# A change to a kernel

A Trainium2 kernel in raw Bass. Each change is traced through the code before it is run; then its result is given, and at the end why.

## The inputs

From the reference program:

~~~python
D_MODEL = 1024
BATCH = 1
SEQ = 128
DEPTH = 2
DEC_BATCH = 1
DEC_SEQ = 256
PAST_LEN = 128
GRID_W = 64
A_WIDTH = D_MODEL // 4
B_WIDTH = D_MODEL // 4
C_WIDTH = D_MODEL // 2
MIX_WIDTH = A_WIDTH + B_WIDTH + C_WIDTH
N_HEADS_ATTN = 8
HEAD_DIM = C_WIDTH // N_HEADS_ATTN
POOL_WINDOWS = (2, 4, 8, 16)
N_POOL_GROUPS = 4
POOL_GROUP_C = B_WIDTH // N_POOL_GROUPS
NA_ROWS_MAX = 8
NA_COLS = 16
NA_QB = NA_COLS
NA_KB = 2 * NA_COLS
PEER_HEADS = 8
PEER_KEYS = 128
PEER_EXPERTS = PEER_KEYS * PEER_KEYS
PEER_TOPK = 16
PEER_QDIM = 256
PEER_HALF = PEER_QDIM // 2
PEER_CHUNK = 128
IN_COLS = 3 * A_WIDTH + B_WIDTH + 3 * C_WIDTH
IN_SPLITS = [A_WIDTH, 2 * A_WIDTH, 3 * A_WIDTH, 3 * A_WIDTH + B_WIDTH,
             3 * A_WIDTH + B_WIDTH + C_WIDTH, 3 * A_WIDTH + B_WIDTH + 2 * C_WIDTH]
N_MOD = 6
EPS = 1e-6
NEG_INF = -1e30
kernel_name = 'hybrid_conv_pool_natten_peer_diffusion_step'
_drawn_inputs = setup_inputs
def setup_inputs(seed: int = 0) -> dict:
    key = jax.random.key(seed)
    ks = jax.random.split(key, 21)
    nrm = jax.random.normal
    f32 = jnp.float32
    D = D_MODEL
    return {
        'x_prompt': nrm(ks[0], (BATCH, SEQ, D), f32),
        'x_sample': nrm(ks[1], (DEC_BATCH, DEC_SEQ, D), f32),
        'c': nrm(ks[2], (DEC_BATCH, D), f32),
        'cache_k': nrm(ks[3], (DEC_BATCH, DEPTH, N_HEADS_ATTN, PAST_LEN, HEAD_DIM), f32),
        'cache_v': nrm(ks[4], (DEC_BATCH, DEPTH, N_HEADS_ATTN, PAST_LEN, HEAD_DIM), f32),
        'c_ctx': nrm(ks[5], (D,), f32),
        'norm1_g': 1.0 + 0.1 * nrm(ks[6], (DEPTH, D), f32),
        'norm2_g': 1.0 + 0.1 * nrm(ks[7], (DEPTH, D), f32),
        'w_ada': nrm(ks[8], (DEPTH, D, N_MOD * D), f32) * (0.5 * D ** -0.5),
        'b_ada': 0.02 * nrm(ks[9], (DEPTH, N_MOD * D), f32),
        'w_in': nrm(ks[10], (DEPTH, D, IN_COLS), f32) * D ** -0.5,
        'conv_w': nrm(ks[11], (DEPTH, 3, A_WIDTH), f32) * 3 ** -0.5,
        'pool_w': nrm(ks[12], (DEPTH, N_POOL_GROUPS, POOL_GROUP_C, POOL_GROUP_C), f32) * POOL_GROUP_C ** -0.5,
        'pool_scale': 1.0 + 0.1 * nrm(ks[13], (DEPTH, B_WIDTH), f32),
        'rpb': 0.1 * nrm(ks[14], (DEPTH, N_HEADS_ATTN, 2 * NA_ROWS_MAX - 1, 2 * NA_COLS - 1), f32),
        'w_out': nrm(ks[15], (DEPTH, MIX_WIDTH, D), f32) * MIX_WIDTH ** -0.5,
        'peer_wq': nrm(ks[16], (DEPTH, D, PEER_HEADS * PEER_QDIM), f32) * D ** -0.5,
        'peer_subkeys': nrm(ks[17], (DEPTH, PEER_HEADS, 2, PEER_KEYS, PEER_HALF), f32) * PEER_HALF ** -0.5,
        'peer_u': nrm(ks[18], (DEPTH, PEER_EXPERTS, D), f32) * D ** -0.5,
        'peer_v': nrm(ks[19], (DEPTH, PEER_EXPERTS, D), f32) * 0.5,
        'final_g': 1.0 + 0.1 * nrm(ks[20], (D,), f32),
    }
def setup_inputs(seed=0):
    import zlib
    import numpy as np
    out = dict(_drawn_inputs(seed))
    spreads = {}
    factors = {'rpb': 7.575}
    for name, (base, spread) in spreads.items():
        noise = np.random.default_rng([zlib.crc32(name.encode()), seed]).standard_normal(out[name].shape)
        drawn = base * np.exp(spread * noise) if base else spread * noise
        out[name] = __import__('jax').numpy.asarray(drawn.astype(out[name].dtype))
    for name, factor in factors.items():
        out[name] = (out[name] * factor).astype(out[name].dtype)
    return out
~~~

## The kernel

This version passes the check below. Parts that the changes do not touch are left out, as marked.

~~~python
from contextlib import ExitStack
import numpy as np
import concourse.bass as bass
from concourse import mybir
F32 = mybir.dt.float32
F32R = mybir.dt.float32r
U32 = mybir.dt.uint32
BF16 = mybir.dt.bfloat16
ALU = mybir.AluOpType
ACT = mybir.ActivationFunctionType
AX = mybir.AxisListType
P = 128
D = 1024
KC = D // P
DEPTH = 2
TCTX, TLAT = 128, 256
T = TCTX + TLAT
TB = T // P
SEGS = ((0, TCTX), (TCTX, T))
EPS = 1e-6
WCOLS = 256
AW = D // 4
CW = D // 2
NH, HD = 8, 64
SCALE = HD ** -0.5
# ... lines 26 to 29 left out
PAD = 8
PW = T + 4 * PAD
SEG_AT = (PAD, TCTX + 3 * PAD)
# ... lines 33 to 35 left out
G = 4
NG = NB // G
NEG = -3.0e38
ROW_ADA, ROW_G1, ROW_G2, ROW_PS, ROW_CONV, ROW_FG, NROWS = 0, 48, 56, 64, 66, 72, 80
SH1, SC1, GT1, SH2, SC2, GT2 = (KC * i for i in range(6))
C_ID, C_ONE, C_IOTA, C_RCNT = 0, 128, 256, 384
NCONST = C_RCNT + 2 * T
# ... lines 43 to 51 stand in the diff
WR = 4
AR = 4
U_PER = NB // 2
V_PER = 2 * NG
SP_OUT0, SP_WQ0 = 2 * N_IN, 2 * (N_IN + N_OUT)
# ... lines 57 to 64 stand in the diff
PIECES = 8
GATE_PIECES = {0: (0, 1, 2), 1: (3, 4, 5), 2: (6, 7)}
TAIL_PIECES = {2: (3,), 3: (4,)}
ROUTE_STEPS = 16
BASE = 16512
class Signal:
    def __init__(self, nc, ctx, name, per, credit=0):
        self.sem = ctx.enter_context(nc.semaphore(name))
        self.per, self.credit = per, credit
    def at(self, l, k):
        return l * self.per + (self.credit + k)
class Chain:
    def __init__(self, eng, sig, base, per):
        self.eng, self.sem, self.base, self.per, self.n = eng, sig.sem, base, per, 0
    def then(self, ins, passed=None):
        self.n += 1
        ins.then_inc(self.sem, 1)
        self.eng.wait_ge(self.sem, self.base + self.n)
        if passed is not None:
            self.eng.sem_inc(passed.sem, 1)
    def close(self):
        assert self.n == self.per, (self.n, self.per)
def build(nc, x_t, c_t, c_rows, vecs_t, w_ada, w_mod, w_in, w_out, w_q, subkeys_t, u_t, v_t, bias_t, pool_t, ck_t, cv_t, consts,
          y_t, k_t, v_n):
    ctx = ExitStack()
    place = [BASE]
    def at(name, shape, dtype=F32, offset=None):
        size = (2 if dtype == BF16 else 4) * int(np.prod(shape[1:]))
        if offset is None:
            offset = place[0]
            place[0] += -(-size // 32) * 32
        assert offset + size <= nc.sbuf_usable_end, (name, offset + size)
        return nc.alloc_sbuf_tensor_at(name, list(shape), dtype, offset=offset)
# ... lines 98 to 102 left out
    vecs = at("vecs", [P, NROWS])
# ... lines 104 to 111 left out
    h_hi = at("h_hi", [P, KC, T], F32R)
    h_lo = at("h_lo", [P, KC, T], F32R)
    u_hi = at("u_hi", [P, 2, KC, P], F32R)
    u_lo = at("u_lo", [P, 2, KC, P], F32R)
    arena = place[0]
    branch = at("branch", [P, 6, T])
    pool_in = at("pool_in", [P, 2, PW])
    pool_s = at("pool_s", [P, 2, PW])
    pool_r = at("pool_r", [P, 2, PW])
    pool_d = at("pool_d", [P, 2, T])
    conv_u = at("conv_u", [P, 2, T])
    qT = at("qT", [P, 4, T])
    kT = at("kT", [P, 4, T])
    vN = at("vN", [P, TB, CW])
    y = at("y", [P, KC, T])
    cV = at("cV", [P, CW])
    cKT = at("cKT", [P, 4, P])
    bias = at("bias", [P, 2, NH, TLAT])
    norm_t = at("norm_t", [P, 3, T])
    pool_blk = at("pool_blk", [P, 2, P])
    mod_raw = at("mod_raw", [P, 8 * P])
    pr = at("pr", [P, 3, KEYS])
    prT = at("prT", [P, 2, 3, P])
    rcnt = at("rcnt", [P, 2, T])
    place[0] = arena
    act_h = at("act_h", [P, AR, T])
    hidden_end = place[0]
    s_sb = at("s_sb", [P, HP, NK])
    s_all = at("s_all", [P, TB - 1, HP, NK])
# ... lines 141 to 155 left out
    place[0] = hidden_end
# ... lines 157 to 167 left out
    ps = ctx.enter_context(nc.psum_tensor([P, 8, 512], F32))
# ... lines 169 to 171 left out
    ones = cst[:, C_ONE:C_ONE + P]
    iota = cst[:, C_IOTA:C_IOTA + P]
    def S(name, per, credit=0):
        return Signal(nc, ctx, name, per, credit)
# ... lines 176 to 181 left out
    vec_rdy = S("vec_rdy", 1)
    w_ld = [S(f"w_ld{i}", 16 * FILLS) for i in range(WR)]
    mix_ld = S("mix_ld", 16)
    w_used = S("w_used", W_PER[0])
    sq_rdy = S("sq_rdy", 2 * KC)
# ... lines 187 to 193 left out
    ada_evac = S("ada_evac", 2)
    ada_tr = S("ada_tr", 2)
    mods_rdy = S("mods_rdy", 2)
    mods_ch = S("mods_ch", 2)
    sh_rdy = S("sh_rdy", 3 * 4)
# ... lines 199 to 206 stand in the diff
    pad_rdy = S("pad_rdy", 1)
    poolw_ld = S("poolw_ld", 16)
# ... lines 209 to 216 stand in the diff
    nmax_rdy = S("nmax_rdy", NU)
    exp_rdy = S("exp_rdy", NU, credit=3)
    pr_rdy = S("pr_rdy", NU)
    t_mm = S("t_mm", NU)
    t_evac = S("t_evac", NU, credit=2)
    o_mm = S("o_mm", NU)
    o_evac = S("o_evac", NU, credit=1)
    xo_mm = S("xo_mm", KC)
    xo_evac = S("xo_evac", KC, credit=2)
# ... lines 226 to 251 left out
    NV = 2 * NB
# ... lines 253 to 271 left out
    block = ctx.enter_context(nc.Block())
    def seg_cols(v):
        return slice(SEGS[v][0], SEGS[v][1])
    def ada_tile(slot):
# ... lines 276 to 282 stand in the diff
    def split_source(l, M):
        return wring[:, split_tile(l, M) % WR, :, (M % 2) * P:(M % 2 + 1) * P]
    def mods_wait(eng, l, which):
        if l == 0:
            eng.wait_ge(mods_rdy.sem, which + 1)
# ... lines 288 to 308 left out
    def _(sp):
        for sig in g_st:
            sp.sem_inc(sig.sem, sig.credit)
        for sig in act_st:
            sp.sem_inc(sig.sem, sig.credit)
        sp.dma_start(cst[:], consts[:, 0:C_RCNT]).then_inc(const_ld.sem, 16)
        sp.dma_start(c_in[:], c_t).then_inc(c_ld.sem, 16)
        sp.dma_start(vec_all[:], vecs_t).then_inc(vec_ld.sem, 16)
# ... lines 317 to 328 stand in the diff
                if n < WR:
                    sp.wait_ge(vlo_rdy.sem, vlo_rdy.at(l, G * (n + 1 - WR)))
                else:
                    sp.wait_ge(w_used.sem, w_used.at(l, n + 1 - WR))
# ... lines 333 to 339 left out
            for n in range(WR):
                sp.wait_ge(w_used.sem, w_used.at(l, W_PER[l] + n + 1 - WR))
# ... lines 342 to 416 left out
        for pair in range(4):
# ... lines 418 to 422 left out
    def _(pool):
        nc.gpsimd.memset(silu_c[:], 0.0).then_inc(zero_rdy.sem, 1)
        def next_modulation():
# ... lines 426 to 451 left out
            pool.sem_inc(next_mods_rdy.sem, 1)
        for l in range(DEPTH):
            pool.wait_ge(xa_evac.sem, xa_evac.at(l, 0))
            pool.sem_inc(pool_passed.sem, 1)
            pool.dma_start(rcnt[:].rearrange("p b t -> p (b t)"), consts[:, C_RCNT:]).then_inc(mix_ld.sem, 16)
            nc.gpsimd.memset(pool_in[:], 0.0).then_inc(pad_rdy.sem, 1)
            pool.dma_start(pool_blk[:], pool_t[l]).then_inc(poolw_ld.sem, 16)
# ... lines 459 to 465 stand in the diff
            pool.wait_ge(kv_st.sem, kv_st.at(l, 32))
            pool.sem_inc(pool_passed.sem, 1)
            if l == 0:
                next_modulation()
    @block.tensor
    def _(pe):
        for sig in (gq_mm, h_mm, v_mm):
            pe.sem_inc(sig.sem, sig.credit)
        def sums(N, blocks):
            for k in blocks:
                pe.wait_ge(sq_rdy.sem, N * KC + (k + 1))
                last = nc.tensor.matmul(ps[:, 5, 0:T], ones, h[:, k], start=(k == 0), stop=(k == KC - 1))
                if k == KC - 1:
                    last.then_inc(sum_mm.sem, 1)
        pe.wait_ge(const_ld.sem, 16)
        for l in range(DEPTH):
            pe.wait_ge(silu_rdy.sem, 1)
# ... lines 483 to 486 left out
            def modulation(n, t, banks):
                tile_in(n)
                w = ada_tile(n % WR)
                cols, half = divmod(t, 2)
                out = slice((cols % 4) * P, (cols % 4 + 1) * P)
                for k in range(KC // 2):
                    for j in range(4):
                        last = nc.tensor.matmul(ps[32 * j:32 * j + 32, banks[cols // 4], out],
                                                silu_c[:, half * (KC // 2) + k], w[:, k, j * P:(j + 1) * P],
                                                start=(half == 0 and k == 0),
                                                stop=(half == 1 and k == KC // 2 - 1))
                last.then_inc(w_used.sem, 1)
            def modulation_turned(part_, banks):
                pe.wait_ge(ada_evac.sem, ada_evac.at(l, part_ + 1))
                for i, bank in enumerate(banks):
                    for k in range(4):
                        at_ = (4 * i + k) * P
                        last = nc.tensor.transpose(ps[:, bank, k * P:(k + 1) * P], mod_raw[:, at_:at_ + P], ident)
                last.then_inc(ada_tr.sem, 1)
            if l == 0:
                for n in range(N_ADA1):
                    modulation(n, n, (6,))
                modulation_turned(0, (6,))
            def columns_split(M):
                pe.wait_ge(cl_rdy.sem, cl_rdy.at(l, M + 1))
# ... lines 512 to 535 stand in the diff
                    for k in range(KC):
                        for i, (hx, w) in enumerate(((h_lo, u_hi), (h_hi, u_hi), (h_hi, u_lo))):
# ... lines 538 to 554 stand in the diff
                q = qT[rows, head // 2, q_cols]
                pe.wait_ge(exp_rdy.sem, exp_rdy.at(l, n - 2))
                bank = s_bank(n)
                if b == 0:
                    nc.tensor.matmul(ps[:, bank, 0:P], q, kT[rows, head // 2, 0:TCTX], start=True, stop=True) \
# ... lines 560 to 566 left out
            scores(0)
            scores(1)
# ... lines 569 to 578 stand in the diff
                    pe.wait_ge(t_evac.sem, t_evac.at(l, n - 1))
                    for k in range(blocks):
                        last = nc.tensor.transpose(ps[:, 2 + n % 2, k * P:(k + 1) * P],
                                                   pr[:, n % 3, k * P:(k + 1) * P], ident)
                    last.then_inc(t_mm.sem, 1)
                if n >= 1:
                    m = n - 1
                    head, b, blocks, _ = unit(m)
                    pair = slice((head // 2) * P, (head // 2 + 1) * P)
                    values = [vN[:, 0, pair]] if b == 0 else [vN[:, 1, pair], vN[:, 2, pair], cV[:, pair]]
                    pe.wait_ge(t_evac.sem, t_evac.at(l, m + 1))
                    pe.wait_ge(o_evac.sem, o_evac.at(l, m))
# ... lines 591 to 594 left out
            pe.wait_ge(o_evac.sem, o_evac.at(l, NU))
            column_blocks(SP_OUT0, KC, xo_mm, xo_evac, 1,
                          after=lambda m: sums(2 * l + 1, [m - 2] if m >= 2 else []))
# ... lines 598 to 600 left out
            def route_scores(tb):
                for n in range(4):
# ... lines 603 to 610 left out
                    if tb == TB - 1 and n % 2:
                        pe.wait_ge(sc_mm.sem, sc_mm.at(l, 4 * tb + n + 1))
                        pe.sem_inc(w_used.sem, 1)
# ... lines 614 to 646 left out
            def unit_step(i, n, last_units):
# ... lines 648 to 650 left out
                pe.wait_ge(vlo_rdy.sem, M + (1 + vlo_rdy.credit))
# ... lines 652 to 655 left out
                for tb in range(TB):
                    cols = slice(tb * P, (tb + 1) * P)
# ... lines 658 to 664 left out
            pe.sem_inc(pe_passed.sem, 1)
# ... lines 666 to 675 left out
        sums(2 * DEPTH, range(KC))
    @block.scalar
    def _(act):
        for sig in (pj_evac, exp_rdy, t_evac, o_evac, pq_evac, s_next, gq_evac, gelu_rdy):
            act.sem_inc(sig.sem, sig.credit)
        def squares(x_in, l, rise, blocks=range(KC)):
            for k in blocks:
                act.wait_ge(x_in.sem, x_in.at(l, rise + k + 1))
                nc.scalar.activation(h[:, k], x[:, k], ACT.Square).then_inc(sq_rdy.sem, 1)
        def root(N):
            act.wait_ge(var_rdy.sem, N + 1)
            nc.scalar.activation(norm_t[:, 1], norm_t[:, 0], ACT.Sqrt).then_inc(std_rdy.sem, 1)
        def high(l, i, src, pair):
            blocks = slice(2 * pair, 2 * pair + 2)
            nc.scalar.copy(h_hi[:, blocks], src[:, blocks]).then_inc(sh_rdy.sem, 1)
        def columns_high(l, M):
            n = split_tile(l, M)
            act.wait_ge(w_ld[n % WR].sem, w_ld[n % WR].at(l, 16 * (n // WR + 1)))
            nc.scalar.copy(u_hi[:, M % 2], split_source(l, M)).then_inc(ch_rdy.sem, 1)
        def norm(N, l, which):
            if which is not None:
                mods_wait(act, l, which)
            for pair in range(4):
                k = 2 * pair
                act.wait_ge(xn_rdy.sem, N * 4 + (pair + 1))
                if which is None:
                    last = nc.scalar.activation(h[:, k], h[:, k], ACT.Copy, scale=vecs[:, ROW_FG + k:ROW_FG + k + 1])
                else:
                    shift = (SH1, SH2)[which]
                    for v in range(2):
                        last = nc.scalar.activation(h[:, k, seg_cols(v)], h[:, k, seg_cols(v)], ACT.Identity,
                                                    scale=gs[l][:, which, k, v:v + 1],
                                                    bias=mods[l][:, shift + k, v:v + 1])
                last.then_inc(h_rdy.sem, 1)
                if which is not None:
                    act.wait_ge(h_rdy.sem, N * 4 + (pair + 1))
                    act.wait_ge(hv_rdy.sem, N * 4 + (pair + 1))
# ... lines 713 to 717 left out
        for l in range(DEPTH):
# ... lines 719 to 721 left out
            nc.scalar.copy(vecs[:], vec_all[:, l]).then_inc(vec_rdy.sem, 1)
            root(2 * l)
            if l == 0:
                act.wait_ge(w_used.sem, w_used.at(l, N_ADA1))
                nc.scalar.copy(mod_raw[:, 0:4 * P], ps[:, 6]).then_inc(ada_evac.sem, 1)
# ... lines 727 to 775 stand in the diff
                    act.wait_ge(t_mm.sem, t_mm.at(l, m + 1))
                    if m >= 2:
                        act.wait_ge(o_mm.sem, o_mm.at(l, m - 1))
                    nc.scalar.copy(prT[:, m % 2].rearrange("p k q -> p (k q)")[:, 0:cols],
                                   ps[:, 2 + m % 2, 0:cols]).then_inc(t_evac.sem, 1)
                if n >= 2:
                    m = n - 2
                    head, _, _, q_cols = unit(m)
                    rows = slice((head % 2) * HD, (head % 2 + 1) * HD)
# ... lines 785 to 793 stand in the diff
                squares(xo_evac, l, 0, (m,))
            root(2 * l + 1)
            norm(2 * l + 1, l, 1)
            act.wait_ge(kv_st.sem, kv_st.at(l, 32))
            for m in range(HP):
                act.wait_ge(pq_mm.sem, pq_mm.at(l, m + 1))
                nc.scalar.copy(pq[:, m], ps[:, m % 2, 0:T]).then_inc(pq_evac.sem, 1)
                if m < HP - 2:
                    columns_high(l, SP_WQ0 + 2 + m)
            for tb in range(TB):
                to = s_sb if tb == 0 else s_all[:, tb - 1]
# ... lines 805 to 808 left out
            def hidden_step(jb, s, split=True, gelu=True):
                J = l * NB + (jb * 8 + s)
                if gelu:
                    p = (s - 1) % AR
                    act.wait_ge(h_mm.sem, J + h_mm.credit)
# ... lines 814 to 816 left out
                if split:
# ... lines 818 to 820 left out
                    act.wait_ge(h_mm.sem, J + h_mm.credit)
# ... lines 822 to 825 left out
            def last_gelu(jb):
                act.wait_ge(h_mm.sem, l * NB + (jb * 8 + h_mm.credit))
                act.wait_ge(act_st[AR - 1].sem, act_st[AR - 1].at(l, 0) + (jb * (8 // AR) - 1) * 16)
                nc.scalar.activation(act_h[:, AR - 1], ps[:, 7, 0:T], ACT.Gelu_apprx_tanh).then_inc(gelu_rdy.sem, 1)
# ... lines 830 to 886 left out
    def _(dve):
        for sig in (xo_evac, vlo_rdy, xa_evac):
            dve.sem_inc(sig.sem, sig.credit)
        V = nc.vector
        def norm(N, which, before=None):
# ... lines 892 to 932 left out
        for l in range(DEPTH):
            def modulation(which, banks, scale, gain):
                dve.wait_ge(ada_tr.sem, ada_tr.at(l, which + 1))
                dve.wait_ge(vec_rdy.sem, vec_rdy.at(l, 1))
                ch = Chain(dve, mods_ch, mods_ch.at(l, which), 1)
                for i, bank in enumerate(banks):
                    rows = slice(16 * (which + i), 16 * (which + i + 1))
                    last = V.tensor_tensor(mods[0][:, rows], ps[:, bank].rearrange("p (j v) -> p j v", v=32)[:, :, 0:2],
                                           vecs[:, rows].unsqueeze(2).to_broadcast([P, 16, 2]), ALU.add)
                ch.then(last)
                ch.close()
                V.scalar_tensor_tensor(gs[0][:, which], mods[0][:, scale:scale + KC], 1.0,
                                       vecs[:, gain:gain + KC].unsqueeze(2).to_broadcast([P, KC, 2]),
# ... lines 946 to 952 stand in the diff
                dve.wait_ge(ch_rdy.sem, ch_rdy.at(l, M + 1))
                V.tensor_tensor(u_lo[:, M % 2], split_source(l, M), u_hi[:, M % 2].bitcast(F32), ALU.subtract) \
                    .then_inc(cl_rdy.sem, 1)
            def ahead():
                if l == 0:
                    modulation(0, (6,), SC1, ROW_G1)
                columns_low(0)
                columns_low(1)
# ... lines 961 to 1018 stand in the diff
                    head, b, _, _ = unit(n)
                    keys = P if b == 0 else KEYS
                    dve.wait_ge(s_mm.sem, s_mm.at(l, n + 1))
# ... lines 1022 to 1037 stand in the diff
                    dve.wait_ge(exp_rdy.sem, exp_rdy.at(l, m + 1))
# ... lines 1039 to 1045 stand in the diff
                add_gated(l, GT1, k % 2, k, xo_evac)
                columns_low(SP_OUT0 + 2 + k)
            norm(2 * l + 1, 1)
            for pair in range(4):
# ... lines 1050 to 1061 left out
            with dve.Fori(0, TB) as tb:
# ... lines 1063 to 1066 left out
                dve.sem_inc(dve_passed.sem, 1)
# ... lines 1068 to 1268 left out
def column_tiles(w, n):
    return w.reshape(DEPTH, KC, P, -1, n).transpose(0, 3, 2, 1, 4).reshape(DEPTH, -1, P, KC * n)
def laid_out(x_prompt, x_sample, c, cache_k, cache_v, c_ctx, norm1_g, norm2_g, w_ada, b_ada, w_in, conv_w, pool_w,
             pool_scale, rpb, w_out, peer_wq, peer_subkeys, peer_u, peer_v, final_g):
    x_t = np.concatenate([x_prompt[0], x_sample[0]]).T.reshape(KC, P, T).transpose(1, 0, 2)
    c_t = np.stack([c_ctx, c[0]]).reshape(2, KC, P).transpose(2, 0, 1)
    rows = [np.concatenate([b_ada[l], norm1_g[l], norm2_g[l], pool_scale[l], conv_w[l].reshape(-1), final_g])
            for l in range(DEPTH)]
    vecs_t = np.stack(rows).reshape(DEPTH, NROWS, P).transpose(2, 0, 1)
    ada = w_ada[0].reshape(2, KC // 2, P, 12, 512).transpose(3, 0, 2, 1, 4).reshape(24, P, -1)
    mod = w_ada[1].reshape(D, N_MOD, 2, P).transpose(1, 3, 2, 0).reshape(N_MOD, P, -1)
    c_rows = np.stack([c_ctx, c[0]]).reshape(1, 2 * D)
# ... lines 1281 to 1284 left out
    for g in range(4):
        half = slice((g % 2) * 64, (g % 2) * 64 + 64)
# ... lines 1287 to 1293 stand in the diff
OUTS = [("y_t", (P, KC, T)), ("k_t", (DEPTH, P, 4, TCTX)), ("v_n", (DEPTH, TCTX, CW))]
def kernel(**inputs):
# ... lines 1296 to 1315 left out
~~~

## The check

Each version is built for the chip and then run in the instruction-level simulator with its race detector on. The run must end, and the outputs must be finite and agree with the reference within bounds. A version can fail by a data race, a semaphore race, a deadlock, NaN or inf, wrong values, a read of memory that it has not written, or a refusal by the build. The simulator fills memory that was never written with NaN and refuses most reads of bytes that still belong to an earlier tile.

## Change 1, to the kernel above

~~~diff
--- before.py
+++ after.py
@@ -43,9 +43,17 @@
 N_ADA1, N_ADA2, N_IN, N_OUT, N_WQ = 8, 16, 10, 4, 8
 N_MOD = 24
 MOD_UNIT = 32
-W_IN0 = (N_ADA1, 0)
-W_ADA2 = (W_IN0[0] + N_IN, None)
-W_OUT0 = (W_ADA2[0] + N_ADA2, N_IN)
+IN_TILES = (4, 5, 6, 7, 8, 9, 3, 0, 1, 2)
+FILL = (6, 7, 0, 1, 4, 5, 2, 3)
+N_QK, N_V = 8, 2 * TB
+N_FIRST = N_QK + N_V
+SP_FILL = N_QK + 4
+ADA_BEHIND = (3, 3, 3, 3, 2, 2, 0, 0, 0, 0)
+W_IN = (tuple(N_ADA1 + i + sum(ADA_BEHIND[:i]) for i in range(N_IN)), tuple(range(N_IN)))
+W_ADA2 = tuple(W_IN[0][i] + 1 + a for i in range(N_IN) for a in range(ADA_BEHIND[i]))
+ADA_AFTER = {1: (0, 1, 2), 3: (3, 4, 5), 5: (6, 7, 8), 7: (9, 10, 11), 8: (12,), 9: (13,), 11: (14,), 12: (15,)}
+PAIRS = ((0, 1, 2, 3), (2, 1, 0, 3), (0, 1, 2, 3))
+W_OUT0 = (N_ADA1 + N_IN + N_ADA2, N_IN)
 W_WQ0 = tuple(n + N_OUT for n in W_OUT0)
 W_SK0 = tuple(n + N_WQ for n in W_WQ0)
 W_PER = tuple(n + 2 for n in W_SK0)
@@ -57,8 +65,6 @@
 N_SPLIT = SP_WQ0 + 2 * N_WQ
 assert all(n % WR == 0 for n in W_PER) and U_PER % WR == 0 and V_PER % WR == 0
 FILLS = (W_PER[0] + U_PER + V_PER) // WR
-ADA_TURN = 18
-OUT_AHEAD = 21
 TOPK_STEPS, GATE_STEPS = 24, 16
 TB_TURNS = (TOPK_STEPS + GATE_STEPS) // 8
 EXP_STEP = 16
@@ -199,8 +205,8 @@
     sl_rdy = S("sl_rdy", 3 * 4)
     ch_rdy = S("ch_rdy", N_SPLIT)
     cl_rdy = S("cl_rdy", N_SPLIT)
-    pj_mm = S("pj_mm", 22)
-    pj_evac = S("pj_evac", 22, credit=2)
+    pj_mm = S("pj_mm", N_FIRST + KC)
+    pj_evac = S("pj_evac", N_FIRST + KC, credit=2)
     kv_st = S("kv_st", 32)
     cache_ld = S("cache_ld", 32)
     bias_ld = S("bias_ld", 16)
@@ -209,8 +215,9 @@
     conv_ch = S("conv_ch", 4)
     pool_ch = S("pool_ch", 6)
     pd_rdy = S("pd_rdy", 1)
-    pool_mm = S("pool_mm", 1)
-    branch_rdy = S("branch_rdy", 1)
+    pool_mm = S("pool_mm", 2)
+    pool_evac = S("pool_evac", 2)
+    branch_rdy = S("branch_rdy", 2)
     NU = 3 * NH
     s_mm = S("s_mm", NU)
     att_ch = S("att_ch", 2 * NU)
@@ -276,7 +283,7 @@
         return wring[:, slot].rearrange("p k n -> p (k n)").rearrange("p (k n) -> p k n", k=KC // 2)
     def split_tile(l, M):
         if M < SP_OUT0:
-            return W_IN0[l] + M // 2
+            return W_IN[l][M // 2]
         if M < SP_WQ0:
             return W_OUT0[l] + (M - SP_OUT0) // 2
         return W_WQ0[l] + (M - SP_WQ0) // 2
@@ -317,12 +324,16 @@
         sp.dma_start(x[:], x_t).then_inc(x_ld.sem, 16)
         for l in range(DEPTH):
             for n in range(W_PER[l]):
-                for first, count, ada in ((0, N_ADA1, 0), (W_ADA2[0], N_ADA2, N_ADA1)):
-                    if l == 0 and first <= n < first + count:
-                        tile = w_ada[n - first + ada]
-                for first, count, src in ((W_IN0[l], N_IN, w_in), (W_OUT0[l], N_OUT, w_out), (W_WQ0[l], N_WQ, w_q)):
-                    if first <= n < first + count:
-                        tile = src[l, n - first]
+                if l == 0 and n < N_ADA1:
+                    tile = w_ada[n]
+                elif l == 0 and n in W_ADA2:
+                    tile = w_ada[N_ADA1 + W_ADA2.index(n)]
+                elif n in W_IN[l]:
+                    tile = w_in[l, W_IN[l].index(n)]
+                elif n < W_WQ0[l]:
+                    tile = w_out[l, n - W_OUT0[l]]
+                elif n < W_SK0[l]:
+                    tile = w_q[l, n - W_WQ0[l]]
                 dst = wring[:, n % WR].rearrange("p k n -> p (k n)")
                 if n >= W_SK0[l]:
                     tile, dst = subkeys_t[l, n - W_SK0[l]], dst[:, 0:8 * P]
@@ -459,7 +470,7 @@
             pool.dma_start(bias[:].rearrange("p a h k -> p (a h k)"), bias_t[l]).then_inc(bias_ld.sem, 16)
             pool.dma_start(cKT[:].rearrange("p k m -> p (k m)"), ck_t[l]).then_inc(cache_ld.sem, 16)
             pool.dma_start(cV[:], cv_t[l]).then_inc(cache_ld.sem, 16)
-            pool.wait_ge(pj_evac.sem, pj_evac.at(l, 22))
+            pool.wait_ge(pj_evac.sem, pj_evac.at(l, N_FIRST))
             pool.sem_inc(pool_passed.sem, 1)
             pool.dma_start(v_n[l], vN[:, 0]).then_inc(kv_st.sem, 16)
             pool.dma_start(k_t[l], kT[:, :, 0:TCTX]).then_inc(kv_st.sem, 16)
@@ -512,24 +523,28 @@
                 if M % 2:
                     pe.sem_inc(w_used.sem, 1)
             def column_blocks(first, count, mm, evac, moving, after=None):
+                order = [2 * pair + b for pair in PAIRS[moving] for b in range(2)]
                 for m in range(count):
                     columns_split(first + m)
                     pe.wait_ge(evac.sem, evac.at(l, m - 1))
-                    for k in range(KC):
-                        if m == 0 and k % 2 == 0:
-                            pe.wait_ge(sl_rdy.sem, sl_rdy.at(l, 4 * moving + k // 2 + 1))
+                    for i, k in enumerate(order):
+                        if m == 0 and i % 2 == 0:
+                            pe.wait_ge(sl_rdy.sem, sl_rdy.at(l, 4 * moving + i // 2 + 1))
                         for n, (w, hx) in enumerate(((u_hi, h_lo), (u_hi, h_hi), (u_lo, h_hi))):
                             last = nc.tensor.matmul(ps[:, m % 2, 0:T], w[:, m % 2, k], hx[:, k],
-                                                    start=(k == 0 and n == 0), stop=(k == KC - 1 and n == 2))
+                                                    start=(i == 0 and n == 0), stop=(i == KC - 1 and n == 2))
                     last.then_inc(mm.sem, 1)
                     if after is not None:
                         after(m)
-            column_blocks(0, 16, pj_mm, pj_evac, 0)
+            def ada_after(block):
+                for t in ADA_AFTER.get(block, ()) if l == 0 else ():
+                    modulation(W_ADA2[t], t, (4, 7))
+            column_blocks(0, N_QK, pj_mm, pj_evac, 0, after=ada_after)
             for n in range(2):
-                columns_split(16 + 2 * n)
-                columns_split(17 + 2 * n)
+                columns_split(N_QK + 2 * n)
+                columns_split(N_QK + 1 + 2 * n)
                 for tb in range(TB):
-                    m = 16 + n * TB + tb
+                    m = N_QK + n * TB + tb
                     cols = slice(tb * P, (tb + 1) * P)
                     out = ps[:, m % 2, 0:WCOLS].rearrange("p (b n) -> p b n", b=2)
                     pe.wait_ge(pj_evac.sem, pj_evac.at(l, m - 1))
@@ -538,17 +553,29 @@
                             last = nc.tensor.matmul(out, hx[:, k, cols], w[:, :, k],
                                                     start=(k == 0 and i == 0), stop=(k == KC - 1 and i == 2))
                     last.then_inc(pj_mm.sem, 1)
+                    ada_after(m)
             if l == 0:
                 pe.wait_ge(mods_rdy.sem, 1)
             pe.wait_ge(poolw_ld.sem, poolw_ld.at(l, 16))
-            pe.wait_ge(vec_rdy.sem, vec_rdy.at(l, 1))
-            pe.wait_ge(pd_rdy.sem, pd_rdy.at(l, 1))
-            for b, bank in enumerate((4, 7)):
-                last = nc.tensor.matmul(ps[:, bank, 0:T], pool_blk[:, b], pool_d[:, b], start=True, stop=True)
-            last.then_inc(pool_mm.sem, 1)
-            pe.wait_ge(pj_evac.sem, pj_evac.at(l, 22))
+            pe.wait_ge(pj_evac.sem, pj_evac.at(l, N_FIRST))
             pe.wait_ge(cache_ld.sem, cache_ld.at(l, 32))
-            pe.wait_ge(branch_rdy.sem, branch_rdy.at(l, 1))
+            def fill(j, third):
+                if third == 0:
+                    columns_split(SP_FILL + j)
+                    pe.wait_ge(pj_evac.sem, pj_evac.at(l, N_FIRST + j - 1))
+                    if j >= 6:
+                        pe.wait_ge(pool_evac.sem, pool_evac.at(l, j - 5))
+                for k in ((0, 1, 2), (3, 4, 5), (6, 7))[third]:
+                    for n, (w, hx) in enumerate(((u_hi, h_lo), (u_hi, h_hi), (u_lo, h_hi))):
+                        last = nc.tensor.matmul(ps[:, (4, 7)[j % 2], 0:T], w[:, j % 2, k], hx[:, k],
+                                                start=(k == 0 and n == 0), stop=(k == KC - 1 and n == 2))
+                if third == 2:
+                    last.then_inc(pj_mm.sem, 1)
+            def pool_mix(b):
+                pe.wait_ge(pd_rdy.sem, pd_rdy.at(l, 1))
+                pe.wait_ge(pj_evac.sem, pj_evac.at(l, N_FIRST + 5 + b))
+                nc.tensor.matmul(ps[:, (4, 7)[b], 0:T], pool_blk[:, b], pool_d[:, b], start=True, stop=True) \
+                    .then_inc(pool_mm.sem, 1)
             def scores(n):
                 head, b, _, q_cols = unit(n)
                 rows = slice((head % 2) * HD, (head % 2 + 1) * HD)
@@ -569,10 +596,14 @@
             for n in range(NU + 1):
                 if n + 2 < NU:
                     scores(n + 2)
-                if l == 0 and n < N_ADA2:
-                    modulation(W_ADA2[0] + n, n, (4, 7))
-                if l == 0 and n == ADA_TURN:
+                if l == 0 and n == 0:
                     modulation_turned(1, (4, 7))
+                if l == 0 and n == 1:
+                    pe.wait_ge(mods_rdy.sem, 2)
+                if n >= 1:
+                    fill(*divmod(n - 1, 3))
+                if n in (17, 20):
+                    pool_mix((17, 20).index(n))
                 if n < NU:
                     head, b, blocks, _ = unit(n)
                     pe.wait_ge(pr_rdy.sem, pr_rdy.at(l, n + 1))
@@ -727,49 +758,47 @@
             columns_high(l, 0)
             columns_high(l, 1)
             norm(2 * l, l, 0)
-            for m in range(22):
+            for m in range(N_FIRST):
                 act.wait_ge(pj_mm.sem, pj_mm.at(l, m + 1))
                 src = ps[:, m % 2, 0:T]
+                if m < 4:
+                    last = nc.scalar.activation(qT[:, m], src, ACT.Copy, scale=SCALE)
+                elif m < N_QK:
+                    last = nc.scalar.copy(kT[:, m - 4], src)
+                else:
+                    n, tb = divmod(m - N_QK, TB)
+                    last = nc.scalar.copy(vN[:, tb, n * WCOLS:(n + 1) * WCOLS], ps[:, m % 2, 0:WCOLS])
+                last.then_inc(pj_evac.sem, 1)
+                if m < N_QK:
+                    columns_high(l, m + 2)
+                if m in (N_QK + TB - 1, N_FIRST - 1):
+                    M = SP_FILL - 2 if m < N_FIRST - 1 else SP_FILL
+                    columns_high(l, M)
+                    columns_high(l, M + 1)
+            def fill_evac(j):
+                act.wait_ge(pj_mm.sem, pj_mm.at(l, N_FIRST + j + 1))
+                m, src = FILL[j], ps[:, (4, 7)[j % 2], 0:T]
                 if m < 6:
                     last = nc.scalar.copy(branch[:, m], src)
-                elif m < 8:
+                else:
                     if m == 6:
                         act.wait_ge(pad_rdy.sem, pad_rdy.at(l, 1))
                     for v in range(2):
                         w = SEGS[v][1] - SEGS[v][0]
                         last = nc.scalar.copy(pool_in[:, m - 6, SEG_AT[v]:SEG_AT[v] + w], src[:, seg_cols(v)])
-                elif m < 12:
-                    last = nc.scalar.activation(qT[:, m - 8], src, ACT.Copy, scale=SCALE)
-                elif m < 16:
-                    last = nc.scalar.copy(kT[:, m - 12], src)
-                else:
-                    n, tb = divmod(m - 16, TB)
-                    last = nc.scalar.copy(vN[:, tb, n * WCOLS:(n + 1) * WCOLS], ps[:, m % 2, 0:WCOLS])
                 last.then_inc(pj_evac.sem, 1)
-                if m < 16:
-                    columns_high(l, m + 2)
-                if m == 18:
-                    columns_high(l, 18)
-                    columns_high(l, 19)
+            if l == 0:
+                act.wait_ge(w_used.sem, w_used.at(l, W_ADA2[-1] + 1))
+                for i, bank in enumerate((4, 7)):
+                    last = nc.scalar.copy(mod_raw[:, i * 4 * P:(i + 1) * 4 * P], ps[:, bank])
+                last.then_inc(ada_evac.sem, 1)
             for n in range(NU + 2):
-                if n == 0:
-                    act.wait_ge(branch_rdy.sem, branch_rdy.at(l, 1))
-                    high(l, 1, y, 0)
-                    high(l, 1, y, 1)
-                if n == OUT_AHEAD:
-                    columns_high(l, SP_OUT0)
-                    columns_high(l, SP_OUT0 + 1)
                 if n < NU:
                     keys = P if unit(n)[1] == 0 else KEYS
                     act.wait_ge(nmax_rdy.sem, nmax_rdy.at(l, n + 1))
                     nc.scalar.activation(pr[:, n % 3, 0:keys], ps[:, s_bank(n), 0:keys], ACT.Exp,
                                          bias=stat[:, n % 3, 1:2], accum_out=stat[:, n % 3, 2:3]) \
                         .then_inc(exp_rdy.sem, 1)
-                if l == 0 and n == ADA_TURN:
-                    act.wait_ge(w_used.sem, w_used.at(l, W_ADA2[0] + N_ADA2))
-                    for i, bank in enumerate((4, 7)):
-                        last = nc.scalar.copy(mod_raw[:, i * 4 * P:(i + 1) * 4 * P], ps[:, bank])
-                    last.then_inc(ada_evac.sem, 1)
                 if 1 <= n <= NU:
                     m = n - 1
                     cols = unit(m)[2] * P
@@ -785,9 +814,23 @@
                     act.wait_ge(o_mm.sem, o_mm.at(l, m + 1))
                     nc.scalar.copy(y[rows, 4 + head // 2, q_cols], ps[rows, 5, 0:P]) \
                         .then_inc(o_evac.sem, 1)
-                if n in (NU // 2 + 1, NU + 1):
+                if n >= 3 and n % 3 == 0:
+                    fill_evac(n // 3 - 1)
+                if n >= 5 and n % 3 == 2 and n // 3 <= 6:
+                    columns_high(l, SP_FILL + 1 + n // 3)
+                if n == NU // 2 + 1:
                     act.wait_ge(o_evac.sem, o_evac.at(l, n - 1))
-                    high(l, 1, y, 2 if n < NU else 3)
+                    high(l, 1, y, 2)
+                if n == NU - 2:
+                    columns_high(l, SP_OUT0)
+                    act.wait_ge(branch_rdy.sem, branch_rdy.at(l, 1))
+                    high(l, 1, y, 1)
+                if n == NU + 1:
+                    columns_high(l, SP_OUT0 + 1)
+                    act.wait_ge(branch_rdy.sem, branch_rdy.at(l, 2))
+                    high(l, 1, y, 0)
+                    act.wait_ge(o_evac.sem, o_evac.at(l, NU))
+                    high(l, 1, y, 3)
             for m in range(KC):
                 act.wait_ge(xo_mm.sem, xo_mm.at(l, m + 1))
                 columns_high(l, SP_OUT0 + 2 + m)
@@ -946,7 +989,7 @@
                                        ALU.add, ALU.mult).then_inc(mods_rdy.sem, 1)
             def low(i, src, pair):
                 blocks = slice(2 * pair, 2 * pair + 2)
-                dve.wait_ge(sh_rdy.sem, sh_rdy.at(l, 4 * i + pair + 1))
+                dve.wait_ge(sh_rdy.sem, sh_rdy.at(l, 4 * i + PAIRS[i].index(pair) + 1))
                 V.tensor_tensor(h_lo[:, blocks], src[:, blocks], h_hi[:, blocks].bitcast(F32), ALU.subtract) \
                     .then_inc(sl_rdy.sem, 1)
             def columns_low(M):
@@ -961,58 +1004,68 @@
             norm(2 * l, 0, before=ahead)
             for pair in range(4):
                 low(0, h, pair)
-            for M in range(2, 10):
+            for M in range(2, SP_FILL + 2):
                 columns_low(M)
-            dve.wait_ge(pj_evac.sem, pj_evac.at(l, 6))
-            ch = Chain(dve, conv_ch, conv_ch.at(l, 0), 4)
-            ch.then(V.tensor_tensor(conv_u[:], branch[:, 4:6], branch[:, 0:2], ALU.mult))
-            columns_low(10)
             def tap(w, b):
                 return vecs[:, ROW_CONV + 2 * w + b:ROW_CONV + 2 * w + b + 1]
-            for b in range(2):
-                last = V.tensor_scalar(y[:, b], conv_u[:, b], tap(1, b), None, ALU.mult)
-            ch.then(last)
-            columns_low(11)
-            for w, to, of in ((0, 1, 0), (2, 0, 1)):
-                for b in range(2):
-                    for lo, hi in SEGS:
-                        n = hi - lo - 1
-                        out = y[:, b, lo + to:lo + to + n]
-                        last = V.scalar_tensor_tensor(out, conv_u[:, b, lo + of:lo + of + n], tap(w, b), out,
-                                                      ALU.mult, ALU.add)
-                ch.then(last)
-                columns_low(12 if w == 0 else 13)
-            ch.close()
-            V.tensor_tensor(y[:, 0:2], y[:, 0:2], branch[:, 2:4], ALU.mult)
-            dve.wait_ge(pj_evac.sem, pj_evac.at(l, 8))
-            ch = Chain(dve, pool_ch, pool_ch.at(l, 0), 6)
-            ch.then(V.tensor_tensor(pool_s[:, :, 1:PW], pool_in[:, :, 0:PW - 1], pool_in[:, :, 1:PW], ALU.add))
-            columns_low(14)
-            ch.then(V.tensor_tensor(pool_r[:, :, 2:PW - 1], pool_s[:, :, 1:PW - 2], pool_s[:, :, 3:PW], ALU.add))
-            columns_low(15)
-            ch.then(V.tensor_tensor(pool_s[:, 1, 4:PW - 3], pool_r[:, 1, 2:PW - 5], pool_r[:, 1, 6:PW - 1], ALU.add))
-            ch.then(V.tensor_tensor(pool_r[64:P, 1, 8:PW - 7], pool_s[64:P, 1, 4:PW - 11], pool_s[64:P, 1, 12:PW - 3],
-                                    ALU.add))
-            columns_low(16)
-            ch.then(V.tensor_copy(pool_s[64:P, :, PAD:PW - PAD], pool_r[64:P, :, PAD:PW - PAD]))
-            dve.wait_ge(mix_ld.sem, mix_ld.at(l, 16))
-            for v, (lo, hi) in enumerate(SEGS):
-                cols = slice(SEG_AT[v], SEG_AT[v] + hi - lo)
-                last = V.tensor_tensor(pool_d[:, :, lo:hi], pool_s[:, :, cols], rcnt[:, :, lo:hi], ALU.mult)
-            ch.then(last)
-            ch.close()
-            columns_low(17)
-            for v, (lo, hi) in enumerate(SEGS):
-                cols = slice(SEG_AT[v], SEG_AT[v] + hi - lo)
-                last = V.tensor_tensor(pool_d[:, :, lo:hi], pool_d[:, :, lo:hi], pool_in[:, :, cols], ALU.subtract)
-            last.then_inc(pd_rdy.sem, 1)
-            columns_low(18)
-            columns_low(19)
-            dve.wait_ge(pool_mm.sem, pool_mm.at(l, 1))
-            for b, bank in enumerate((4, 7)):
-                last = V.tensor_scalar(y[:, 2 + b], ps[:, bank, 0:T], vecs[:, ROW_PS + b:ROW_PS + b + 1], None,
-                                       ALU.mult)
-            last.then_inc(branch_rdy.sem, 1)
+            pool_c = Chain(dve, pool_ch, pool_ch.at(l, 0), 6)
+            conv_c = Chain(dve, conv_ch, conv_ch.at(l, 0), 4)
+            def branch_step(n):
+                if n == 7:
+                    dve.wait_ge(pj_evac.sem, pj_evac.at(l, N_FIRST + 2))
+                    pool_c.then(V.tensor_tensor(pool_s[:, :, 1:PW], pool_in[:, :, 0:PW - 1], pool_in[:, :, 1:PW],
+                                                ALU.add))
+                if n == 8:
+                    pool_c.then(V.tensor_tensor(pool_r[:, :, 2:PW - 1], pool_s[:, :, 1:PW - 2], pool_s[:, :, 3:PW],
+                                                ALU.add))
+                if n == 10:
+                    pool_c.then(V.tensor_tensor(pool_s[:, 1, 4:PW - 3], pool_r[:, 1, 2:PW - 5], pool_r[:, 1, 6:PW - 1],
+                                                ALU.add))
+                    pool_c.then(V.tensor_tensor(pool_r[64:P, 1, 8:PW - 7], pool_s[64:P, 1, 4:PW - 11],
+                                                pool_s[64:P, 1, 12:PW - 3], ALU.add))
+                if n == 11:
+                    pool_c.then(V.tensor_copy(pool_s[64:P, :, PAD:PW - PAD], pool_r[64:P, :, PAD:PW - PAD]))
+                    dve.wait_ge(mix_ld.sem, mix_ld.at(l, 16))
+                    for v, (lo, hi) in enumerate(SEGS):
+                        cols = slice(SEG_AT[v], SEG_AT[v] + hi - lo)
+                        last = V.tensor_tensor(pool_d[:, :, lo:hi], pool_s[:, :, cols], rcnt[:, :, lo:hi], ALU.mult)
+                    pool_c.then(last)
+                    pool_c.close()
+                if n == 13:
+                    for v, (lo, hi) in enumerate(SEGS):
+                        cols = slice(SEG_AT[v], SEG_AT[v] + hi - lo)
+                        last = V.tensor_tensor(pool_d[:, :, lo:hi], pool_d[:, :, lo:hi], pool_in[:, :, cols],
+                                               ALU.subtract)
+                    last.then_inc(pd_rdy.sem, 1)
+                if n in (17, 20):
+                    b = (17, 20).index(n)
+                    dve.wait_ge(pool_mm.sem, pool_mm.at(l, b + 1))
+                    last = V.tensor_scalar(y[:, 2 + b], ps[:, (4, 7)[b], 0:T], vecs[:, ROW_PS + b:ROW_PS + b + 1], None,
+                                           ALU.mult)
+                    last.then_inc(pool_evac.sem, 1)
+                    if b == 1:
+                        dve.wait_ge(pool_evac.sem, pool_evac.at(l, 2))
+                        dve.sem_inc(branch_rdy.sem, 1)
+                if n == 19:
+                    dve.wait_ge(pj_evac.sem, pj_evac.at(l, N_FIRST + 6))
+                    conv_c.then(V.tensor_tensor(conv_u[:], branch[:, 4:6], branch[:, 0:2], ALU.mult))
+                if n == 21:
+                    for b in range(2):
+                        last = V.tensor_scalar(y[:, b], conv_u[:, b], tap(1, b), None, ALU.mult)
+                    conv_c.then(last)
+                if n in (22, 23):
+                    w, to, of = ((0, 1, 0), (2, 0, 1))[n - 22]
+                    for b in range(2):
+                        for lo, hi in SEGS:
+                            size = hi - lo - 1
+                            out = y[:, b, lo + to:lo + to + size]
+                            last = V.scalar_tensor_tensor(out, conv_u[:, b, lo + of:lo + of + size], tap(w, b), out,
+                                                          ALU.mult, ALU.add)
+                    conv_c.then(last)
+                if n == 24:
+                    conv_c.close()
+                    dve.wait_ge(pj_evac.sem, pj_evac.at(l, N_FIRST + KC))
+                    V.tensor_tensor(y[:, 0:2], y[:, 0:2], branch[:, 2:4], ALU.mult).then_inc(branch_rdy.sem, 1)
             ch = Chain(dve, att_ch, att_ch.at(l, 0), 2 * NU)
             for n in range(NU + 1):
                 if n < NU:
@@ -1022,16 +1075,8 @@
                     ch.then(V.reduce_max(stat[:, n % 3, 0:1], ps[:, s_bank(n), 0:keys], AX.X))
                     V.tensor_scalar(stat[:, n % 3, 1:2], stat[:, n % 3, 0:1], -1.0, None, ALU.mult) \
                         .then_inc(nmax_rdy.sem, 1)
-                if l == 0 and n == ADA_TURN + 2:
+                if l == 0 and n == 0:
                     modulation(1, (4, 7), SC2, ROW_G2)
-                if n == 2:
-                    low(1, y, 0)
-                    low(1, y, 1)
-                if n == NU // 2 + 2:
-                    low(1, y, 2)
-                if n == OUT_AHEAD:
-                    columns_low(SP_OUT0)
-                    columns_low(SP_OUT0 + 1)
                 if n >= 1:
                     m = n - 1
                     keys = P if unit(m)[1] == 0 else KEYS
@@ -1039,7 +1084,18 @@
                     ch.then(V.reciprocal(stat[:, m % 3, 3:4], stat[:, m % 3, 2:3]))
                     V.tensor_scalar(pr[:, m % 3, 0:keys], pr[:, m % 3, 0:keys], stat[:, m % 3, 3:4], None,
                                     ALU.mult).then_inc(pr_rdy.sem, 1)
+                branch_step(n)
+                if n >= 6 and n % 3 == 0 and n <= 21:
+                    columns_low(SP_FILL + n // 3)
+                if n == NU // 2 + 2:
+                    low(1, y, 2)
+                if n == NU - 2:
+                    columns_low(SP_OUT0)
+                if n == NU - 1:
+                    low(1, y, 1)
             ch.close()
+            columns_low(SP_OUT0 + 1)
+            low(1, y, 0)
             low(1, y, 3)
             for k in range(KC):
                 dve.wait_ge(xo_mm.sem, xo_mm.at(l, k + 1))
@@ -1287,7 +1343,7 @@
         pool_t[:, half, g // 2, half] = pool_w[:, g]
     ck_t = cache_k[0].transpose(0, 1, 3, 2).reshape(DEPTH, 4, P, P).transpose(0, 2, 1, 3).reshape(DEPTH, P, CW)
     cv_t = cache_v[0].transpose(0, 2, 1, 3).reshape(DEPTH, P, CW)
-    return [x_t, c_t, c_rows, vecs_t, ada, mod, column_tiles(w_in, WCOLS), column_tiles(w_out, WCOLS),
+    return [x_t, c_t, c_rows, vecs_t, ada, mod, column_tiles(w_in, WCOLS)[:, list(IN_TILES)], column_tiles(w_out, WCOLS),
             column_tiles(peer_wq, WCOLS), sk, u_t, v_t, bias_layout(rpb), pool_t, ck_t, cv_t, constants()]
 NAMES = ["x_t", "c_t", "c_rows", "vecs_t", "w_ada", "w_mod", "w_in", "w_out", "w_q", "subkeys_t", "u_t", "v_t", "bias_t", "pool_t",
          "ck_t", "cv_t", "consts"]
~~~

### Trace

1. Hunks in order.
 - Constants: `IN_TILES`, `FILL`, `ADA_BEHIND`, `W_IN`, `W_ADA2`, `PAIRS` and `ADA_AFTER` appear. `ADA_TURN` and `OUT_AHEAD` go.
 - Semaphores: pj_mm and pj_evac stay at 14+8=22 per layer. pool_mm, pool_evac and branch_rdy get 2.
 - split_tile and the SP load loop: wring tile order.
 - Pool queue: the store of vN and kT waits for pj_evac 14.
 - PE: `column_blocks` gets a pair order. Modulation (banks 4, 7) moves between projections. `fill` (banks 4, 7, reading u_hi, u_lo, h_hi, h_lo) and `pool_mix` enter the attention loop.
 - ACT: evacuation order, `fill_evac`, new places for `columns_high` and `high`.
 - DVE: the `low` index, `branch_step`, new places for `columns_low` and `low`.
 - Host: w_in tiles permuted.

2. Ring numbering. W_IN[0] is 8, 12, 16, 20, 24, 27, 30, 31, 32, 33. W_ADA2 is 9-11, 13-15, 17-19, 21-23, 25, 26, 28, 29. W_OUT0[0] is 34, so W_PER keeps its value. PE consumes tile 8 at M=1, then 9-11 after block 1, tile 12 at M=3, tile 24 at M=9, 25 and 26 after m=8 and 9, tile 27 at M=11, 28 and 29 after m=11 and 12. That is load order, so no cycle arises there.

3. Are the w_used increments ordered among themselves? Modulation uses `last.then_inc(w_used.sem, 1)` on a matmul; columns_split uses `pe.sem_inc(w_used.sem, 1)`. The PSUM page of the Trainium skill says a sequencer-only instruction waits only for dispatch of earlier engine work, not for completion. After tiles 9-11 PE issues block 2 (24 matmuls), then at M=3 waits cl_rdy 4. That comes from columns_high(3), issued after pj_mm 2, which precedes tiles 9-11. Nothing makes tile 11's matmul finish before tile 12's sem_inc, so SP's `w_used >= 12` for tile 15 can be met early. This is possible in principle. Whether the simulator lets a sem_inc overtake is not shown.

4. Split buffers in the fill phase. For fill j >= 2, ACT runs columns_high(12+j) at n=3j-1, after fill_evac(j-2) at n=3j-3. DVE runs columns_low at n=3j, and PE splits at n=3j+1. With j=2 the turns are 5, 6, 7 and with j=7 they are 20, 21, 22. M=20 is made at n=22, after fill_evac(6) at n=21; M=21 at n=25, after fill_evac(7) at n=24. u_hi and u_lo are kept in order.

5. Banks 4 and 7. Fill j waits `N_FIRST + j - 1`, meaning fill j-2 is evacuated. pool_mix(0) at n=17 waits for evacuations 0-4, and fill 6 at n=19 waits pool_evac 1. pool_mix(1) at n=20 waits for 0-5, and fill 7 at n=22 waits pool_evac 2. Modulation's banks are released by `pe.wait_ge(mods_rdy.sem, 2)` before fill 0. Both banks close.

6. Possible cycle at n=0: DVE modulation(1) needs ada_tr 2, PE's turn needs ada_evac 2, and ACT copies before its own loop once w_used reaches 30. Tile 29 is used before the attention loop, so it proceeds. At the end, PE fill(7, 2) at n=24 needs nothing from ACT's turn 24; PE then waits t_evac 24, which ACT does before fill_evac(7). ACT at n=22 waits branch_rdy 1, raised by DVE at n=20. No cycle is found.

7. Which buffers do the fills read as moving operand? `hx[:, k]` with h_lo and h_hi, k from 0 to 7, for j=0..7, on PE turns 1 to 24. Who writes h_hi in those turns? ACT keeps `if n == NU // 2 + 1:` with `high(l, 1, y, 2)`. NU is 24, so at n=13 it executes `nc.scalar.copy(h_hi[:, blocks], src[:, blocks])` on blocks 4:6. Before the change all projections were issued and evacuated by then. Now four fills remain.

8. By hand: fill 4 covers PE turns 13, 14, 15. Turn 14 is third 1, k=3, 4, 5, and reads h_hi[:, 4] and h_hi[:, 5]. Before `high`, ACT waits only `o_evac` at n-1=12. Before its turn 14 fill, PE waits pr_rdy 14, t_evac (given before `high` in ACT's turn 13), o_evac (likewise before it), and for scores(16) exp_rdy 14, which ACT raised at the start of turn 13. No PE wait in the attention loop before that fill names sh_rdy or sl_rdy, and no ACT wait before the copy names fill 4 or later (fill_evac(3) at n=12 covers only fill 3). The write and the reads are unordered, and fills 5, 6, 7 read the same blocks later still.

9. The same for h_lo: DVE `low(1, y, 2)` at n=14 writes h_lo[:, 4:6], and PE reads it in fill 4 third 1 onward. At n=22 ACT `high(l, 1, y, 1)` writes h_hi[:, 2:4], while fill 7 reads k=2 in PE turn 22 and k=3 in turn 23. Pair 0 is written only after fill_evac(7), so it is safe. Had fill 4 won the race, fills 5-7 would still multiply attention output instead of the normed input.

10. Tile contents. Fill j=4 has M=16, W_IN index 8, `IN_TILES[8]` = 1, so old blocks 2 and 3. `FILL[4]`=4 stores them in branch[:, 4:6]. Tile 2 goes to branch[:, 2:4]. conv_u is then old 2:4 times old 0:2, gated by old 4:6, so factor and gate are exchanged. That is finite but wrong, seen only at the end comparison.

11. Pair order: PAIRS[1]=(2,1,0,3) matches `high` at 13, 22, 25, 25. `PAIRS[i].index(pair) + 1` gives 1..4 in that order, and PE's order list agrees. Conv and pool chains close at 4 and 6.

12. Weighing. The unordered overwrite of h_hi and h_lo blocks by ACT and DVE while PE fills still read them is present on every schedule in layer 0. The exchanged branch tiles give wrong values but only at the end. The mixed w_used increments are earlier, yet depend on how the sequencer is modelled. The forecast is a data race on h_hi in the attention loop.

Verdict before the run: it fails with a data race (chance of passing: 2 in 100).

### Result

The version failed with a semaphore race.

~~~text
SemaphoreRace: PE (I-1683) increments semaphore 112:w_used from 12 to 13 and is not ordered after SP (I-160)'s wait for it >= 10, which can be met by PE (I-1621) (incremented it to 10) and also by this update: on hardware the wait may pass after either.
~~~

## Trying a fix

Step 3 found it: tile 10's matmul raises w_used to 10, releasing SP's wait for tile 13, while tile 12's sem_inc makes 13. `columns_split` must wait for all earlier tiles' counts. Steps 8, 9 and 10 also hold; pairs 2 and 1 move behind fill 7 and `IN_TILES` follows `FILL`.

~~~diff
--- before.py
+++ after.py
@@ -44,5 +44,5 @@
 N_MOD = 24
 MOD_UNIT = 32
-IN_TILES = (4, 5, 6, 7, 8, 9, 3, 0, 1, 2)
+IN_TILES = (4, 5, 6, 7, 8, 9, 3, 0, 2, 1)
 FILL = (6, 7, 0, 1, 4, 5, 2, 3)
 N_QK, N_V = 8, 2 * TB
@@ -522,4 +522,5 @@
                 pe.wait_ge(cl_rdy.sem, cl_rdy.at(l, M + 1))
                 if M % 2:
+                    pe.wait_ge(w_used.sem, w_used.at(l, split_tile(l, M)))
                     pe.sem_inc(w_used.sem, 1)
             def column_blocks(first, count, mm, evac, moving, after=None):
@@ -819,16 +820,14 @@
                 if n >= 5 and n % 3 == 2 and n // 3 <= 6:
                     columns_high(l, SP_FILL + 1 + n // 3)
-                if n == NU // 2 + 1:
-                    act.wait_ge(o_evac.sem, o_evac.at(l, n - 1))
-                    high(l, 1, y, 2)
                 if n == NU - 2:
                     columns_high(l, SP_OUT0)
+                if n == NU + 1:
+                    columns_high(l, SP_OUT0 + 1)
+                    act.wait_ge(o_evac.sem, o_evac.at(l, NU))
+                    high(l, 1, y, 2)
                     act.wait_ge(branch_rdy.sem, branch_rdy.at(l, 1))
                     high(l, 1, y, 1)
-                if n == NU + 1:
-                    columns_high(l, SP_OUT0 + 1)
                     act.wait_ge(branch_rdy.sem, branch_rdy.at(l, 2))
                     high(l, 1, y, 0)
-                    act.wait_ge(o_evac.sem, o_evac.at(l, NU))
                     high(l, 1, y, 3)
             for m in range(KC):
@@ -1088,12 +1087,10 @@
                 if n >= 6 and n % 3 == 0 and n <= 21:
                     columns_low(SP_FILL + n // 3)
-                if n == NU // 2 + 2:
-                    low(1, y, 2)
                 if n == NU - 2:
                     columns_low(SP_OUT0)
-                if n == NU - 1:
-                    low(1, y, 1)
             ch.close()
             columns_low(SP_OUT0 + 1)
+            low(1, y, 2)
+            low(1, y, 1)
             low(1, y, 0)
             low(1, y, 3)
~~~

The increment to 13 now follows the counts up to 12, so it follows the one to 10. PE waits only for tiles it has already issued or released, so no cycle comes from that. Every `high` and `low` of y follows fill_evac(7), and `PAIRS[1]` keeps its order. The remaining risk is a semaphore or buffer order in left-out lines, such as the dropped vec_rdy wait on PE. A pass is more likely than not. Chance of passing: 69 in 100.

The patched version passed the check.

The pass confirms that the patched version builds and agrees with the reference in the simulator; it was not run on a chip. The wait cures the fault. "tile 10's matmul" is wrong: tile 9's raises `w_used` to 10. PE gives up queueing past unfinished modulation at odd splits, and the early splits of y pairs 2 and 1 are gone. The `IN_TILES` and `high`/`low` hunks were not tested alone.

## Why change 1 failed

The rule is on the PSUM page of the Trainium skill: a sequencer-only instruction waits only until earlier engine work is dispatched, not complete. In the earlier kernel PE passed `ada_evac`, which ACT raised after waiting for all the modulation increments, before its next `sem_inc` on `w_used`. A chip could be harmed: SP could overwrite tile 9 while PE reads it (not run).

The trace in hindsight. Step 3 found the mechanism and the page's rule but stopped at "Whether the simulator lets a sem_inc overtake is not shown". Step 12 then demoted it as depending "on how the sequencer is modelled". The rule leaves the order unguaranteed, and the place comes long before the attention loop, so it should have ranked first. Step 3's example for tile 15 is also possible; the reported wait guards tile 13.

Step 12 itself calls the `w_used` increments earlier, yet forecasts the h_hi race, which could show only from ACT's turn 13 of the attention loop.

Steps 7-9 name a fault the code supports: no printed wait separates `high(l, 1, y, 2)` from fill 4. Step 10's exchanged branch tiles also follow from the printed tables. No run reached either in the failing version, and the patched version removes both.

To carry over. When a change interleaves increments attached to engine instructions with sequencer `sem_inc` on the same semaphore, check each `sem_inc` against every wait that counts the earlier increments and not this one. It is safe when it is ordered after the increments which that wait counts, or after the wait itself. If neither order exists, treat it as a semaphore race at the first such place.
